# A change to a kernel

A Trainium2 kernel in raw Bass. Each change is traced through the code before it is run; then its result is given, and at the end why.

## The inputs

From the reference program:

~~~python
D_MODEL = 1024
BATCH = 1
SEQ = 256
DEPTH = 1
GRID_W = 64
CTX_LEN = 256
RMS_EPS = 1e-6
D_MIX = 2 * D_MODEL
HEAD_DIM = 64
SSD_WIDTH = D_MIX // 2
SSD_HEADS = SSD_WIDTH // HEAD_DIM
SSD_GROUPS = 4
SSD_HPG = SSD_HEADS // SSD_GROUPS
SSD_STATE = 128
SSD_CONV = 5
SSD_CHUNK = 128
SSD_CONV_DIM = SSD_WIDTH + 2 * SSD_GROUPS * SSD_STATE
HY_WIDTH = D_MIX - SSD_WIDTH
HY_HEADS = HY_WIDTH // HEAD_DIM
HY_ORDER = 2
HY_SHORT = 3
HY_EMB = 33
HY_BANDS = (HY_EMB - 1) // 2
HY_HIDDEN = 64
HY_TARGET = 1e-2
HY_FAST_DECAY = 0.3
HY_SLOW_DECAY = 1.5
HY_MAX_DECAY = math.log(HY_TARGET) / HY_FAST_DECAY
HY_MIN_DECAY = math.log(HY_TARGET) / HY_SLOW_DECAY
PEER_HEADS = 8
PEER_KEYS = 128
PEER_EXPERTS = PEER_KEYS * PEER_KEYS
PEER_TOPK = 16
PEER_DKEY = 256
PEER_BLOCK = 128
OFF_XBC = SSD_WIDTH
OFF_DT = OFF_XBC + SSD_CONV_DIM
OFF_HY = OFF_DT + 2 * SSD_HEADS
D_IN_PROJ = OFF_HY + (HY_ORDER + 1) * HY_WIDTH
DEPTH_2 = 2
CHUNK = 64
D_MIX_2 = D_MODEL
A_HEADS = 6
A_HEAD_DIM = 64
def setup_inputs(seed=0):
    out = dict(first_inputs(seed))
    for name, value in second_inputs(seed + 1).items():
        if name != "x":
            out[name + "_2"] = value
    return out
def setup_inputs(seed=0):
    import zlib
    import numpy as np
    out = dict(_drawn_inputs(seed))
    spreads = {}
    factors = {'ssd_d': 3.331,
     'ssd_norm': 3.019,
     'a_w_up_2': 7.981,
     'a_ln_b_2': 3.832,
     'a_v_down_2': 4.089,
     'a_v_up_2': 4.314,
     'c_ln_g_2': 3.414,
     'c_ln_b_2': 12.549}
    for name, (base, spread) in spreads.items():
        noise = np.random.default_rng([zlib.crc32(name.encode()), seed]).standard_normal(out[name].shape)
        drawn = base * np.exp(spread * noise) if base else spread * noise
        out[name] = jnp.asarray(drawn.astype(out[name].dtype))
    for name, factor in factors.items():
        out[name] = (out[name] * factor).astype(out[name].dtype)
    return out
~~~

## The kernel

This version passes the check below. Parts that the changes do not touch are left out, as marked.

~~~python
import math
from contextlib import ExitStack
import numpy as np
import concourse.bass as bass
from concourse import mybir
ACT = mybir.ActivationFunctionType
ALU = mybir.AluOpType
F32 = mybir.dt.float32
F32R = mybir.dt.float32r
I32 = mybir.dt.int32
U32 = mybir.dt.uint32
AX_X = mybir.AxisListType.X
P = 128
D = 1024
KD = D // P
T = 256
TT = T // P
EPS = 1e-6
BANK = 512
# ... lines 20 to 33 left out
AT = AW // P
# ... lines 35 to 44 left out
FD, FE, NE = 2816, 3584, 8
# ... lines 46 to 58 left out
class Constants:
    def __init__(self, cols, ident, ones, zero):
        self.cols, self.ident, self.ones, self.zero = cols, ident, ones, zero
# ... lines 62 to 75 left out
class Stage:
# ... lines 77 to 89 left out
        return self.stack.enter_context(self.nc.psum_tensor(f"{self.name}_{name}", shape, dtype))
    def sem(self, name):
# ... lines 92 to 97 stand in the diff
                x_tok, oT, fT, hT_hi, hT_lo, g1bc, g2bc, modT, xbcT, hyT, z_tok, dtT, tables):
    RING, SPLIT, GROUP = 8, 3, 4
# ... lines 100 to 116 left out
    with Stage(nc, "inp") as st:
# ... lines 118 to 139 left out
        pm = [ps(f"pm{n}", [P, BANK]) for n in range(2)]
# ... lines 141 to 143 left out
        ptx = (pt, pm[0])
        pcol = pc[:, 0:6 * KD * 2].rearrange("p (n j) -> p n j", j=2)
        pz = [[pm[0], pm[1]], [pc, pt]]
# ... lines 147 to 154 left out
        squared, mean_ready, root_ready, xn_ready, t_psum, t_read, mod_used, pm_read, col_psum, col_ready, gate_psum, gate_ready = (sem(n) for n in (
            "squared", "mean_ready", "root_ready", "xn_ready", "t_psum", "t_read", "mod_used", "pm_read", "col_psum", "col_ready",
# ... lines 157 to 165 left out
        with nc.Block() as block:
# ... lines 167 to 209 left out
            def _(pe):
# ... lines 211 to 286 left out
                pe.wait_ge(xn_ready, 1)
# ... lines 288 to 351 left out
            def _(act):
                act.dma_start(k.cols[:], cols).then_inc(cols_loaded, 16)
                act.dma_start(k.ident[:], ident).then_inc(ident_loaded, 16)
# ... lines 355 to 464 left out
            def _(dve):
# ... lines 466 to 526 left out
                i.then_inc(xn_ready, 1)
# ... lines 528 to 599 left out
def stage_ssd(nc, k, tables, norm, tri, xbcT, z_tok, dtT, xtok, ytok, oT):
# ... lines 601 to 604 left out
    with Stage(nc, "ssd") as st:
# ... lines 606 to 625 left out
        bank = [ps(f"p{n}", [P, BANK]) for n in range(RING)]
        pg, py, po = ps("pg", [P, BANK]), ps("py", [P, BANK]), ps("po", [P, 2, BANK])
        p0, prow = bank[2], bank[3]
# ... lines 629 to 638 left out
        with nc.Block() as block:
# ... lines 640 to 644 left out
            def _(pe):
                for s in range(4):
                    i = pe.transpose(p0[:, s * NDT:(s + 1) * NDT], dtT[:, s * P:(s + 1) * P], k.ident[0:NDT, 0:NDT])
                i.then_inc(dt_psum, 1)
                def hold(times, width=BANK):
                    for _ in range(times):
                        pe.matmul(py[:, 0:width], k.zero[:], xbcT[:, 0:2, :].rearrange("p c t -> p (c t)")[:, 0:width], start=True, stop=True, skip_group_check=True)
# ... lines 652 to 657 left out
                for n in range(10):
# ... lines 659 to 661 left out
                    for j in range(4):
                        src = (xbcT[:, (n % 2) * 4 + j, (n // 2) * P:(n // 2 + 1) * P] if n < 8 else
                               xbcT[:, 8 + j, (n - 6) * P:(n - 5) * P])
                        i = pe.transpose(bank[n % 2][:, j * P:(j + 1) * P], src, k.ident[:])
# ... lines 666 to 703 left out
                def sums_of(h):
                    if h >= RING:
                        pe.wait_ge(diff_ready, h - 2)
                    for j in range(2):
                        row = k.ident[32 * j:32 * j + HEADS, 32 * j + h + j:32 * j + h + j + 1].to_broadcast([HEADS, P])
                        i = pe.matmul(bank[(h + j) % RING][:], row, cumr[32 * j:32 * j + HEADS, :], start=True, stop=True)
                    i.then_inc(bc_psum, 1)
                def head_out(h):
# ... lines 712 to 716 left out
                    for l in range(TT):
                        terms = [(Mf, s, 0) for s in range(l + 1)] + [(Mb, s, 1) for s in range(l, TT)]
                        for n, (mat, s, d) in enumerate(terms):
                            i = pe.matmul(py[:, l * T + hh * HD:l * T + (hh + 1) * HD], mat[:, b, s, l * P:(l + 1) * P],
                                          xw[:, s, g, d, hh * HD:(hh + 1) * HD], start=n == 0, stop=n == len(terms) - 1, skip_group_check=True)
# ... lines 722 to 729 left out
                for h in range(HEADS):
# ... lines 731 to 736 left out
                    if h % HPG == 2 and g + 1 < GROUPS:
                        gates_of(g + 1)
# ... lines 739 to 744 stand in the diff
                    for j in range(4):
                        c = 2 * n + j // 2
# ... lines 747 to 752 stand in the diff
                act.activation(alog[:], tables["alog"][:], ACT.Exp).then_inc(al_ready, 1)
                def raw(n):
# ... lines 755 to 759 left out
                    act.activation(dst, bank[n % 2][:], ACT.Copy).then_inc(x_read, 1)
# ... lines 761 to 776 left out
                def shifted(h):
# ... lines 778 to 781 left out
                    for s in range(TT):
                        i = act.activation(tmp[:, h % 2, s], bank[h % RING][:, T:2 * T], ACT.Identity, bias=nacum[:, s, HEADS + h:HEADS + h + 1])
# ... lines 784 to 811 left out
                for n in range(4):
                    act.wait_ge(o_psum, n + 1)
                    act.activation(oT[:, 2 * n:2 * n + 2, :].rearrange("p c t -> p (c t)"), bank[n % 2][:], ACT.Copy).then_inc(o_read, 1)
# ... lines 815 to 956 left out
def stage_tail(nc, k, fbias, norm, dft, dftT, spectra, hyT, oT, x_src, w, gate, modT, x_tok, fT, ring, ring_loaded, wq):
    with Stage(nc, "hy") as st:
# ... lines 959 to 973 left out
        pA = [ps(f"pA{n}", [P, BANK]) for n in range(2)]
        pU = [ps(f"pU{n}", [P, 2, BANK]) for n in range(2)]
        pY = [ps(f"pY{n}", [P, BANK]) for n in range(2)]
        pm = pU
# ... lines 978 to 983 left out
        x_loaded, ws_loaded, mix_psum, x_ready, x_squared, x_mean, x_root, xn_ready, n_psum, n_read_dve, n_read_act = (sem(n) for n in (
            "x_loaded", "ws_loaded", "mix_psum", "x_ready", "x_squared", "x_mean", "x_root", "xn_ready", "n_psum", "n_read_dve", "n_read_act"))
# ... lines 986 to 988 left out
        with nc.Block() as block:
# ... lines 990 to 1016 left out
            def _(pe):
                def rows(n):
# ... lines 1019 to 1021 left out
                    for j in range(4):
                        i = pe.transpose(pA[n % 2][:, j * P:(j + 1) * P], hyT[:, what * 8 + half * 4 + j, a * P:(a + 1) * P], k.ident[:])
# ... lines 1024 to 1036 left out
                def inverse(s):
# ... lines 1038 to 1041 left out
                    for a in range(TT):
                        n = 0
                        for part, src in ((0, pr), (1, pq)):
                            for ft in range(2):
                                i = pe.matmul(pY[a][:], G[:, o, part, ft, a * P:(a + 1) * P], src[:, s % 2, ft], start=n == 0, stop=n == 3)
                                n += 1
# ... lines 1048 to 1053 stand in the diff
                forward(0, 1)
                pe.wait_ge(t_read, 4)
# ... lines 1056 to 1071 left out
                def products(a, h, conv):
                    for n in range(KD):
# ... lines 1074 to 1076 left out
                        wt = w_conv[h][:, n] if conv else w_ssd[:, n] if h == 0 else w_more[:, n] if n < 4 else w_ssd[:, KD + n - 4]
                        i = pe.matmul(pm[a][:, h], oT[:, kk, a * P:(a + 1) * P], wt, start=kk == 0, stop=kk == 2 * KD - 1)
# ... lines 1079 to 1084 stand in the diff
                            pe.wait_ge(n_read_dve if n == 0 else n_read_act, a)
                        for j in range(4):
                            kd = 4 * n + j
                            i = pe.transpose(pA[n][:, j * P:(j + 1) * P], xn[:, a, kd * P:(kd + 1) * P], k.ident[:])
# ... lines 1089 to 1095 left out
                for n in range(4):
# ... lines 1097 to 1099 left out
                    for j in range(4):
                        cc, a = 2 * n + j // 2, j % 2
                        i = pe.transpose(pA[n % 2][:, j * P:(j + 1) * P], v[:, a, cc * P:(cc + 1) * P], k.ident[:])
# ... lines 1103 to 1111 left out
            def _(act):
                for n in range(12):
# ... lines 1114 to 1116 left out
                    act.activation(dst[:, half * BANK:(half + 1) * BANK], pA[n % 2][:], ACT.Copy).then_inc(t_read, 1)
# ... lines 1118 to 1121 left out
                for n in range(4):
                    act.wait_ge(o_psum, n + 1)
                    act.activation(oT[:, KD + 2 * n:KD + 2 * n + 2, :].rearrange("p c t -> p (c t)"), pA[n % 2][:], ACT.Copy).then_inc(o_read, 1)
                def shifted(a):
                    act.wait_ge(n_psum, 2 * a + 2)
                    for j in range(4):
                        kd = 4 + j
                        i = act.activation(fT[:, kd, a * P:(a + 1) * P], pA[1][:, j * P:(j + 1) * P], ACT.Identity,
# ... lines 1130 to 1143 left out
            def _(dve):
# ... lines 1145 to 1166 left out
                def gated(s):
# ... lines 1168 to 1171 left out
                    for a in range(TT):
                        c.tick(dve.scalar_tensor_tensor(out=vb[:, a], in0=pY[a][:], scalar=1.0 / T, in1=vb[:, a], op0=ALU.mult, op1=ALU.add))
# ... lines 1174 to 1229 left out
                def scaled(a):
# ... lines 1231 to 1236 left out
                    dve.tensor_scalar(xn[:, a], x_tok[:, a], xrs[:, a:a + 1], None, ALU.mult).then_inc(xn_ready, 1)
# ... lines 1238 to 1257 left out
def stage_project_norm(nc, k, name, x_tok, outT, scale=None, modT=None, w=None, srcT=None, gate=None, out_tok=None, row=None, xn=None, x_src=None):
    kt = w.shape[2] if w is not None else 0
    with Stage(nc, name) as st:
# ... lines 1261 to 1268 left out
        pm = ps("pm", [P, TT, 2, BANK])
        pt = ps("pt", [P, 2, BANK])
        w_loaded, mix_psum, x_ready, squared, mean_ready, root_ready, xn_ready, t_psum, t_read, loaded, x_loaded, ch = (sem(n) for n in (
            "w_loaded", "mix_psum", "x_ready", "squared", "mean_ready", "root_ready", "xn_ready", "t_psum", "t_read", "loaded", "x_loaded", "chain"))
        with nc.Block() as block:
# ... lines 1274 to 1283 left out
            def _(pe):
# ... lines 1285 to 1290 left out
                if outT is not None:
                    pe.wait_ge(xn_ready, 1)
                    for n in range(KD // 2):
                        if n >= 2:
                            pe.wait_ge(t_read, n - 1)
                        for j in range(4):
                            kd, a = 2 * n + j // 2, j % 2
                            i = pe.transpose(pt[:, n % 2, j * P:(j + 1) * P], xn[:, a, kd * P:(kd + 1) * P], k.ident[:])
# ... lines 1299 to 1310 left out
            def _(dve):
# ... lines 1312 to 1314 left out
                for n in range(2 * TT if kt else 0):
# ... lines 1316 to 1318 left out
                    if gate is not None:
                        if n:
                            dve.wait_ge(x_ready, n)
                        c.link(dve.tensor_tensor(tmp[:], pm[:, a, h], gate[:, h * BANK:(h + 1) * BANK], ALU.mult))
                        dve.tensor_tensor(xs, xs, tmp[:], ALU.add).then_inc(x_ready, 1)
                    else:
                        dve.tensor_tensor(xs, pm[:, a, h], xs, ALU.add).then_inc(x_ready, 1)
# ... lines 1326 to 1342 left out
                i.then_inc(xn_ready, 1)
                if outT is None:
                    dve.wait_ge(xn_ready, 1)
# ... lines 1346 to 1356 left out
def stage_route(nc, k, wq, u, subkT, iota, fT, fh, fl, stash, G, stored, us, u_loaded, vs, values, v_loaded):
# ... lines 1358 to 1372 left out
    with Stage(nc, "route") as st:
# ... lines 1374 to 1390 left out
        pS, pT, pg = ps("pS", [P, 2, BANK]), ps("pT", [P, BANK]), ps("pg", [P, 2, 2, BANK])
# ... lines 1392 to 1396 left out
        with nc.Block() as block:
# ... lines 1398 to 1412 left out
            def _(pool):
                for c in range(T // GATE_RUN):
                    pool.wait_ge(g_read, (c + 1) * RUN)
# ... lines 1416 to 1421 stand in the diff
                    else:
                        pe.wait_ge(ul_ready, NUMBER[n] + 1)
                    if n >= 2:
                        pe.wait_ge(s_out, n - 1)
                    for kd in range(KD):
                        if n == 0 and kd % 4 == 0:
                            pe.wait_ge(f_ready, kd // 4 + 1)
                        if n in WHOLE:
                            m = pe.matmul(pS[:, n % 2, 0:T], us[:, n % RING, kd], fT[:, kd], start=kd == 0, stop=kd == KD - 1)
                            continue
                        half = NUMBER[n] % 2
                        for q, (w, x) in enumerate(((uh[:, half, kd], fh), (uh[:, half, kd], fl), (ul[:, half, kd], fh))):
                            m = pe.matmul(pS[:, n % 2, 0:T], w, x[:, kd], start=kd == 0 and q == 0, stop=kd == KD - 1 and q == 2)
# ... lines 1435 to 1444 left out
                def turn(a):
# ... lines 1446 to 1448 left out
                    for n, src in enumerate((e1, e2, gt.rearrange("p h k -> p (h k)"))):
                        i = pe.transpose(pT[:, n * P:(n + 1) * P], src, k.ident[:])
# ... lines 1451 to 1471 left out
            def _(act):
# ... lines 1473 to 1480 left out
                def out(n):
                    act.wait_ge(s_psum, n + 1)
                    if n < NQ:
                        act.activation(qT[:, n, :], pS[:, n % 2, 0:T], ACT.Copy).then_inc(s_out, 1)
                    else:
                        act.activation(stash[:, n - NQ], pS[:, n % 2, 0:T], ACT.Gelu).then_inc(s_out, 1)
# ... lines 1487 to 1632 left out
def stage_experts(nc, k, u, v, us, vs, v_loaded, fh, fl, stash, G, stored, g2bc, x_tok, row, ahead):
    RING, NJ, STEP = 4, PK, 8
    with Stage(nc, "exp") as st:
# ... lines 1636 to 1649 left out
        pS = ps("pS", [P, 2, BANK])
# ... lines 1651 to 1657 left out
        AHEAD, AHEAD_V = 2, RING
# ... lines 1659 to 1671 left out
        with nc.Block() as block:
# ... lines 1673 to 1720 left out
            def _(pe):
                pe.nop().then_inc(s_psum, AHEAD)
                pe.nop().then_inc(v_used, AHEAD_V)
                for a in range(TT):
                    for h in range(2):
                        pe.matmul(pO[:, a, h], k.zero[:], stash[:, 0:2], start=True, stop=False, skip_group_check=True)
                def scores(i, j):
# ... lines 1728 to 1730 left out
                    for kd in range(KD):
                        for q, (w, x) in enumerate(((uh[:, j % 2, kd], fh), (uh[:, j % 2, kd], fl), (ul[:, j % 2, kd], fh))):
                            m = pe.matmul(pS[:, j % 2, 0:T], w, x[:, kd], start=kd == 0 and q == 0, stop=kd == KD - 1 and q == 2)
                    m.then_inc(s_psum, 1)
                def piece(j, a, h):
                    ts, hs = slice(a * P, (a + 1) * P), slice(h * BANK, (h + 1) * BANK)
                    for w, x in ((ah, vh[:, j % RING, hs]), (ah, vl[:, j % RING, hs]), (al, vh[:, j % RING, hs])):
                        m = pe.matmul(pO[:, a, h], w[:, j % RING, ts], x, start=False, stop=False, skip_group_check=True)
# ... lines 1739 to 1747 left out
                def step(i, j, last, end=False):
                    if not last:
                        scores(i + (j + 1) // STEP, (j + 1) % STEP)
                    if end and j >= STEP - RING:
# ... lines 1752 to 1764 left out
                                    m = piece(late, 1, h)
                                m.then_inc(o_psum, 1)
# ... lines 1767 to 1772 stand in the diff
                def keys(i, j):
                    n = i * STEP + j - EARLY
# ... lines 1775 to 1781 left out
                def step(i, j, last, end=False):
# ... lines 1783 to 1788 left out
                    act.activation(ge[:, j % 2], pS[:, j % 2, 0:T], ACT.Gelu).then_inc(ge_ready, 1)
# ... lines 1790 to 1891 left out
def stage_norm_z(nc, k, l, x_tok, inverse, scale, w_a, w_b, w_c, up, v_down, v_up, pair_ones, masks, q_g, kv_g, zaT, zb, zc, vfirst, pre, ahead=None):
    RING, AHEAD, WIDE_AHEAD = 4, 2, 4
# ... lines 1894 to 1900 left out
    with Stage(nc, f"z{l}") as st:
# ... lines 1902 to 1925 left out
        pz = ps("pz", [P, AHEAD, BANK])
# ... lines 1927 to 1929 left out
        b_loaded, c_loaded, xn_ready, t_psum, hh_ready, hl_ready = (sem(n) for n in (
            "b_loaded", "c_loaded", "xn_ready", "t_psum", "hh_ready", "hl_ready"))
# ... lines 1932 to 1940 left out
        with nc.Block() as block:
# ... lines 1942 to 1962 left out
            def _(pool):
                pool.wait_ge(hl_ready, KD // 2)
                pool.memset(rst[:], 1.0).then_inc(zeroed, 1)
                pool.wait_ge(zeroed, 1)
                pool.memset(chunks(rst[:])[:, :, 0:1], 0.0).then_inc(zeroed, 1)
# ... lines 1968 to 1974 stand in the diff
                        i = pe.transpose((pt, pc)[n // 2][:, n % 2, j * P:(j + 1) * P], xn[:, a, kd * P:(kd + 1) * P], k.ident[:])
                    i.then_inc(t_psum, 1)
# ... lines 1977 to 1994 left out
                def spread_out():
                    pe.wait_ge(spread_ready, 1)
                    for j in range(AT):
                        for a in range(TT):
                            at = (a * AT + j) * P
                            i = pe.transpose(pt[:, j // 2, j % 2 * T + a * P:j % 2 * T + (a + 1) * P], spread[:, at:at + P], k.ident[:])
# ... lines 2001 to 2013 left out
                for n in range(ZT):
# ... lines 2015 to 2017 left out
                    for kd in range(KD):
                        if n == 0 and kd % 2 == 0:
                            pe.wait_ge(hl_ready, kd // 2 + 1)
                        for j, (a, b) in enumerate(((wh, hh), (wh, hl), (wl, hh))):
                            i = pe.matmul(pz[:, n % AHEAD, 0:T], a[:, n % AHEAD, kd], b[:, kd], start=kd == 0 and j == 0, stop=kd == KD - 1 and j == 2)
# ... lines 2023 to 2027 left out
                for u, (what, kd) in enumerate(UNITS):
# ... lines 2029 to 2037 left out
                    if l and u == 5:
# ... lines 2039 to 2044 stand in the diff
                    act.wait_ge(w_loaded[n % RING], 16 * (n // RING) + 16)
# ... lines 2046 to 2115 left out
                for n in range(ZT):
                    act.wait_ge(z_psum, n + 1)
                    act.wait_ge(za_ready, max(n - AHEAD + 2, 1))
                    act.activation(raw[:, n % AHEAD, 1:T + 1], pz[:, n % AHEAD, 0:T], ACT.Copy).then_inc(raw_ready, 1)
# ... lines 2120 to 2151 left out
            def _(dve):
# ... lines 2153 to 2155 left out
                if not ahead:
                    i.then_inc(xn_ready, 1)
# ... lines 2158 to 2256 left out
def stage_mixers(nc, k, l, w_uq, w_ukv, pos, invf, head_g, b_out_g, amask,
# ... lines 2258 to 2265 left out
    with Stage(nc, f"rw{l}") as st:
        sb, ps, sem = st.sb, st.ps, st.sem
        mk, po_ = pre["mk"], pre["po"]
        bd = {n: pre[n] for n in ("AT", "BT", "KT", "RT")} | {n: sb(n, [P, NM, CH]) for n in ("At", "Bh", "Kh", "V", "NT", "KA", "RB", "RK", "Tm", "TT", "W")}
# ... lines 2270 to 2290 left out
        sx, pT = (ap.rearrange("p (h t) -> p h t", t=T) for ap in (X, Y))
# ... lines 2292 to 2309 left out
        pA = [ps(f"p{n}", [P, BANK]) for n in range(2)]
# ... lines 2311 to 2334 left out
        with nc.Block() as block:
# ... lines 2336 to 2359 left out
            def _(pe):
                def side():
                    pe.wait_ge(q["m_qk_ready"], 1)
                    for n in (0, 3, 1, 4, 2, 5):
                        u = (0, 3, 1, 4, 2, 5).index(n)
                        if u >= 2:
                            pe.wait_ge(q["m_t_read"], u - 1)
                        for j in range(4):
                            h, a = 2 * n + j // 2, j % 2
                            i = pe.transpose(M[u % 2][0:BQK, j * P:(j + 1) * P], qk[:, a, h, :], k.ident[:])
                        i.then_inc(q["m_t_psum"], 1)
                        if u == 1:
                            pe.wait_ge(q["g_v_ready"], 1)
                            pe.wait_ge(q["g_masked"], 1)
                            for a in range(TT):
                                for gr in range(CG):
                                    at = a * CW + gr * CGD
                                    i = pe.matmul(pA[1][:, at:at + CGD], ws[:, gr], vc[:, a, gr * CGD:(gr + 1) * CGD], start=True, stop=True)
                            i.then_inc(q["g_sv_psum"], 1)
                        yield
                    for n in range(9):
                        if n >= 3:
                            values(n - 3)
                        if 2 <= n < 2 + BHEADS:
                            weights(n - 2)
                        if n < BHEADS:
                            scores(n)
                        yield
                        if n == 1:
                            pe.wait_ge(q["g_yn_ready"], 1)
                            for j in range(2):
                                for a in range(TT):
                                    at = (2 * j + a) * P
                                    i = pe.transpose(pA[0][:, at:at + P], y[:, a, j * P:(j + 1) * P], k.ident[:])
                            i.then_inc(q["g_t_psum"], 1)
                        yield
                        yield
# ... lines 2397 to 2403 left out
                def weights(h):
# ... lines 2405 to 2407 left out
                    pe.transpose(M[1][:, 0:P], sx[:, 2 * h, 0:P], k.ident[:])
                    for j in range(2):
                        i = pe.transpose(M[1][:, T + j * P:T + (j + 1) * P], sx[:, 2 * h + 1, j * P:(j + 1) * P], k.ident[:])
                    i.then_inc(q["m_pt_psum"], 1)
                def values(h):
# ... lines 2413 to 2417 left out
                    pe.matmul(pA[0][:, hs], pT[:, 2 * h, 0:P], v[:, 0, h, :], start=True, stop=True)
                    for j in range(2):
                        i = pe.matmul(pA[1][:, hs], pT[:, 2 * h + 1, j * P:(j + 1) * P], v[:, j, h, :], start=j == 0, stop=j == 1)
                    if h == BHEADS - 1:
                        i.then_inc(q["m_o_psum"], 1)
                for a in range(TT):
                    for j in range(3):
                        i = pe.transpose(M[a][:, j * P:(j + 1) * P], zb[:, a, j * P:(j + 1) * P], k.ident[:])
# ... lines 2426 to 2443 left out
                def fill(phase, lhs, rhs, *needs):
                    for p in range(AT):
# ... lines 2446 to 2454 left out
                        for c in range(NCH):
                            x = p * NCH + c
# ... lines 2457 to 2464 stand in the diff
                pe.wait_ge(q["diag_ready"], 1)
                fill("BH", "BT", "RK")
# ... lines 2467 to 2470 left out
                fill("RB", "BT", "RT")
                fill("RK", "KT", "RT")
# ... lines 2473 to 2479 stand in the diff
                for _ in attend:
                    pass
# ... lines 2482 to 2490 left out
                for ck in range(NCH):
                    if ck:
                        pe.wait_ge(q["s_read"], ck)
                        for p in range(AT):
                            for s in HALVES:
                                i = pe.matmul(pA[0][s, p * CH:(p + 1) * CH], bd["AT"][s, p * NCH + ck], S[s, p, ck], start=True, stop=True)
# ... lines 2497 to 2500 left out
                        if ck == NCH - 1:
                            pe.wait_ge(q["m_on_ready"], 1)
                            pe.wait_ge(q["bonus_read"], 1)
                            for a in range(TT):
                                for j in range(3):
                                    i = pe.transpose(M[a][:, j * P:(j + 1) * P], o[:, a, j * P:(j + 1) * P], k.ident[:])
                            i.then_inc(q["m_ot_psum"], 1)
                        pe.wait_ge(q["u_read"], ck)
                    if ck < NCH - 1:
                        for p in range(AT):
                            x = p * NCH + ck
                            for s in HALVES:
                                pe.matmul(pA[1][s, p * CH:(p + 1) * CH], bd["Bh"][s, x], bd["NT"][s, x], start=True, stop=False)
                            for s in HALVES:
                                i = pe.matmul(pA[1][s, p * CH:(p + 1) * CH], bd["Kh"][s, x], bd["V"][s, x], start=False, stop=True)
# ... lines 2516 to 2523 left out
                    if ck == 0:
                        pe.wait_ge(q["bonus_in"], 1)
                        pe.wait_ge(q["m_s_ready"], BHEADS)
                        pe.wait_ge(q["m_pt_read"], BHEADS)
# ... lines 2528 to 2539 stand in the diff
                for a in range(TT):
                    act.activation(cT[:, :, a * P:(a + 1) * P], M[a][:, 0:3 * P].rearrange("p (j t) -> p j t", t=P), ACT.Copy).then_inc(q["m_c_read"], 1)
# ... lines 2542 to 2568 left out
                for n in range(6):
                    next(lift)
                squared(0)
                keep_bank("AT", "At", 0)
                next(lift)
                keep_bank("AT", "At", 1)
                next(lift)
# ... lines 2576 to 2610 left out
                act.activation(oT[:, 2 * AT:KD, :].rearrange("p j t -> p (j t)"), pA[0][:], ACT.Copy).then_inc(q["g_out"], 1)
                for h in range(BHEADS):
                    act.wait_ge(q["m_pt_psum"], h + 1)
                    act.activation(pT[:, 2 * h, 0:P], M[1][:, 0:P], ACT.Copy)
                    act.activation(pT[:, 2 * h + 1, :], M[1][:, T:2 * T], ACT.Copy).then_inc(q["m_pt_read"], 1)
# ... lines 2616 to 2640 left out
            def _(dve):
# ... lines 2642 to 2652 left out
                        i = dve.tensor_copy(out, src)
                    i.then_inc(q["bank_read"], 1)
# ... lines 2655 to 2661 stand in the diff
                        dve.wait_ge(q["m_squared"], a + 1)
                        c.tick(dve.tensor_reduce(h1[:, a * NHH:(a + 1) * NHH], qs[:, a], AX_X, ALU.add))
# ... lines 2664 to 2703 left out
                    for gr in range(CG):
                        gs = slice(gr * CGD, (gr + 1) * CGD)
                        i = dve.scalar_tensor_tensor(out=y[:, :, gs], in0=pA[1][:].rearrange("p (a n) -> p a n", a=TT)[:, :, gs],
# ... lines 2707 to 2714 left out
                    for h in range(BHEADS):
# ... lines 2716 to 2728 left out
                        if h == 0:
                            dve.wait_ge(q["g_yroot_ready"], 1)
                            c.link(dve.reciprocal(y1[:], y3[:]))
                            for a in range(TT):
# ... lines 2733 to 2739 stand in the diff
                empty("BH", "Bh")
                dve.wait_ge(q["bank_read"], 2 * AT)
# ... lines 2742 to 2761 left out
                attend = side()
                empty("KA", "KA", mask=LT_)
                empty("RB", "RB", mask=LE_)
# ... lines 2765 to 2770 stand in the diff
                for _ in attend:
                    pass
# ... lines 2773 to 2775 left out
                for a in range(TT):
                    i = dve.tensor_tensor(o[:, a].rearrange("p (h n) -> p h n", n=BV), pA[a][:, 0:AW].rearrange("p (h n) -> p h n", n=BV),
# ... lines 2778 to 2784 left out
                for ck in range(NCH):
                    Z = bd["NT"][:].rearrange("p (j c) n -> p j c n", c=NCH)[:, :, ck]
                    if ck:
                        dve.wait_ge(q["u_psum"], ck)
                        dve.tensor_tensor(Z, pA[0][:, 0:AT * CH].rearrange("p (j n) -> p j n", n=CH), Z, ALU.add).then_inc(q["u_read"], 1)
# ... lines 2790 to 2801 left out
                    if ck < NCH - 1:
                        dve.wait_ge(q["s_psum"], ck + 1)
                        src = pA[1][:, 0:AT * CH].rearrange("p (j n) -> p j n", n=CH)
# ... lines 2805 to 2843 left out
def stage_omix_halves(nc, k, l, x_tok, oT, w, w_loaded, hT, xn, row, dense=None, choice=None):
    with Stage(nc, f"omix{l}") as st:
# ... lines 2846 to 2848 left out
        pm = [[ps(f"pm{a}{h}", [P, BANK]) for h in range(2)] for a in range(TT)]
        pt = [ps(f"pt{n}", [P, BANK]) for n in range(2)]
        mix_psum, x_ready, squared, mean_ready, root_ready, xn_ready, t_psum, t_read_dve, t_read_act, ch = (sem(n) for n in (
            "mix_psum", "x_ready", "squared", "mean_ready", "root_ready", "xn_ready", "t_psum", "t_read_dve", "t_read_act", "chain"))
        split = sem("split")
        if choice:
# ... lines 2855 to 2861 left out
        with nc.Block() as block:
            @block.sync
            def _(sp):
# ... lines 2865 to 2869 left out
                if choice:
                    for dst, src in choice["loads"]:
                        sp.dma_start(dst, src).then_inc(choice["loaded"], 16)
                    for a in range(TT):
                        sp.wait_ge(xn_ready, a + 1)
                        sp.dma_start(choice["tokens"][a * P:(a + 1) * P], xn[:, a]).then_inc(choice["tokens_stored"], 16)
# ... lines 2876 to 2881 stand in the diff
                            pe.wait_ge(t_read_dve, 2 * (a - 1) + n + 1)
                        elif a:
                            pe.wait_ge(t_read_dve if n == 0 else t_read_act, a)
                        for j in range(4):
                            kd = 4 * n + j
                            i = pe.transpose(pt[n][:, j * P:(j + 1) * P], xn[:, a, kd * P:(kd + 1) * P], k.ident[:])
                        i.then_inc(t_psum, 1)
                pe.wait_ge(w_loaded, 32)
                for n, (a, h) in enumerate(PIECES):
# ... lines 2891 to 2893 left out
                    for kd in range(KD):
                        if n == 0:
                            i = pe.matmul(pm[a][h][:], oT[:, kd, ts], w[:, h, kd], start=kd == 0, stop=kd == KD - 1)
# ... lines 2897 to 2900 left out
                        for x, (o, v) in enumerate(((oh, wh), (ol, wh), (oh, wl))):
                            i = pe.matmul(pm[a][h][:], o[:, kd, ts], v[:, at % SLOTS, kd % 2], start=kd == 0 and x == 0, stop=kd == KD - 1 and x == 2)
# ... lines 2903 to 2907 left out
                if choice:
                    pe.wait_ge(choice["loaded"], 16 * len(choice["loads"]))
                    pe.wait_ge(t_read_dve, 1)
                    pe.wait_ge(t_read_act, 1)
                    for kd in range(KD):
# ... lines 2913 to 2918 stand in the diff
                    if dense:
                        for n in range(2):
# ... lines 2921 to 2960 left out
            def _(dve):
                c = Chain(dve, ch)
                def added(n):
# ... lines 2964 to 2966 left out
                    dve.tensor_tensor(x_tok[:, a, hs], pm[a][h][:], x_tok[:, a, hs], ALU.add).then_inc(x_ready, 1)
                def normed(a):
# ... lines 2969 to 2975 left out
                    dve.scalar_tensor_tensor(out=xn[:, a], in0=x_tok[:, a], scalar=xrs[:, a:a + 1], in1=rowt[:],
                                             op0=ALU.mult, op1=ALU.mult).then_inc(xn_ready, 1)
# ... lines 2978 to 3014 left out
                if choice:
                    dve.wait_ge(l_psum, 1)
                    dve.tensor_copy(choice["lg"][:, 0], pl[:])
                kept(1)
def stage_moe(nc, k, choice, w, hT, xn, x_tok, rows, out):
# ... lines 3020 to 3033 left out
    with Stage(nc, "moe") as st:
# ... lines 3035 to 3044 left out
        st.sems += [choice["loaded"], choice["tokens_stored"]]
# ... lines 3046 to 3056 left out
        pB, pT, pX, pM = ps("pB", [P, 4, BANK]), ps("pT", [P, BANK]), ps("pX", [P, 2, BANK]), ps("pM", [P, BANK])
        pY = pB[:, 2:4]
# ... lines 3059 to 3080 left out
        with nc.Block() as block:
# ... lines 3082 to 3115 left out
            def _(pe):
# ... lines 3117 to 3205 left out
                def last(p):
# ... lines 3207 to 3210 left out
                    for n, (a, h) in enumerate(OUTPUTS):
                        bank = pB[:, n] if n < 2 else pX[:, n - 2]
                        pe.matmul(bank, Pg[:, a], y[:, h * BANK:(h + 1) * BANK], start=True, stop=True).then_inc(o_psum, 1)
                passes(pe, one, last)
            @block.scalar
            def _(act):
# ... lines 3217 to 3234 left out
                def turned(p, g):
                    act.wait_ge(t_psum, p * GROUPS + g + 1)
                    act.activation(ah[:], pT[:], ACT.Copy).then_inc(ah_ready, 1)
                def outputs(p):
# ... lines 3239 to 3241 left out
                    act.activation(y[:].rearrange("p (h n) -> p h n", h=2), pY[:], ACT.Identity, scale=tokg[:, 1:2]).then_inc(y_ready, 1)
# ... lines 3243 to 3261 left out
                def last(p):
                    act.wait_ge(used, AHEAD_USED + p * PASS)
                    act.wait_ge(y_free, p + 1)
                    act.activation(y[:, 0:BANK], pY[:, 0], ACT.Copy).then_inc(yl_act, 1)
# ... lines 3266 to 3293 left out
            def _(dve):
# ... lines 3295 to 3374 left out
                def turned(p, g):
                    dve.wait_ge(ah_ready, p * GROUPS + g + 1)
                    dve.tensor_tensor(al[:], pT[:].rearrange("p (b t) -> p b t", t=P), ah[:], ALU.subtract).then_inc(al_ready, 1)
# ... lines 3378 to 3427 left out
                def last(p):
# ... lines 3429 to 3434 left out
                    dve.tensor_copy(y[:, BANK:2 * BANK], pY[:, 1]).then_inc(yl_dve, 1)
# ... lines 3436 to 3441 left out
def stage_ffn(nc, k, wg, wu, wd, x_tok, inverse, early):
    NS, RING = wg.shape[0], 4
    NB = (NS - 1) // RING
    AHEAD = 2
    with Stage(nc, "dense") as st:
# ... lines 3447 to 3454 left out
        pS = ps("pS", [P, 2, 2, T])
# ... lines 3456 to 3466 left out
        with nc.Block() as block:
# ... lines 3468 to 3484 left out
            def _(pe):
                pe.nop().then_inc(s_psum, AHEAD)
                pe.nop().then_inc(d_used, AHEAD)
                for a in range(TT):
                    for h in range(2):
                        pe.matmul(pO[:, a, h], k.zero[:], x_tok[:, 0, 0:BANK], start=True, stop=False, skip_group_check=True)
                def up(i, j):
# ... lines 3492 to 3494 left out
                    for b in range(2):
                        for kd in range(KD):
                            for q, (w, x) in enumerate(((uh[:, j % 2, b, kd], hh), (uh[:, j % 2, b, kd], hl), (ul[:, j % 2, b, kd], hh))):
                                m = pe.matmul(pS[:, j % 2, b], w, x[:, kd], start=kd == 0 and q == 0, stop=kd == KD - 1 and q == 2)
                    m.then_inc(s_psum, 1)
                def step(i, j, last):
# ... lines 3501 to 3505 left out
                    for a in range(TT):
                        ts = slice(a * P, (a + 1) * P)
                        for h in range(2):
                            hs = slice(h * BANK, (h + 1) * BANK)
                            for w, x in ((ah, dh[:, j % 2, hs]), (ah, dl[:, j % 2, hs]), (al, dh[:, j % 2, hs])):
                                m = pe.matmul(pO[:, a, h], w[:, j % 2, ts], x, start=False, stop=False, skip_group_check=True)
                            if last and (a, h) != (TT - 1, 1):
                                m.then_inc(o_psum, 1)
# ... lines 3514 to 3519 stand in the diff
                def weights(i, j):
                    act.wait_ge(u_loaded[j], i * 32 + 32)
                    act.wait_ge(s_psum, i * RING + j + 1)
                    act.activation(uh[:, j % 2], us[:, j], ACT.Copy).then_inc(uh_ready, 1)
                def step(i, j, last):
# ... lines 3525 to 3532 left out
                    act.activation(sg[:, j % 2], pS[:, j % 2, 0], ACT.Silu).then_inc(sg_ready, 1)
# ... lines 3534 to 3543 left out
            def _(dve):
# ... lines 3545 to 3549 left out
                def step(i, j, last):
# ... lines 3551 to 3557 left out
                    dve.tensor_tensor(at[:], pS[:, j % 2, 1], sg[:, j % 2], ALU.mult).then_inc(ch, 1)
# ... lines 3559 to 3577 left out
def host_arrays(inputs):
# ... lines 3579 to 3611 left out
    out = dict(x=i["x"], ctx=i["ctx"], cols=np.ascontiguousarray(cols), ident=np.eye(P, dtype=np.float32), sel=sel,
# ... lines 3613 to 3697 left out
        def keep(stack, name, shape, side=None):
# ... lines 3699 to 3709 left out
def first_block(nc, k, a, keep, seam, x_tok, ahead):
    with ExitStack() as block:
        g2bc, fT = keep(block, "g2bc", [P, D]), keep(seam, "fT", [P, KD, T], "right")
        with ExitStack() as mixer:
            g1bc, modT, oT = keep(mixer, "g1bc", [P, D]), keep(mixer, "modT", [P, 6 * KD, 2]), keep(mixer, "oT", [P, 2 * KD, T])
            ring_loaded = [nc.alloc_semaphore(f"key_ring_loaded{n}") for n in range(4)]
            with ExitStack() as inputs, ExitStack() as ssd_in:
# ... lines 3717 to 3724 left out
                tables["loaded"] = nc.alloc_semaphore("ssd_tables")
# ... lines 3726 to 3745 left out
def second_layer(nc, k, l, a, keep, seam, carried, x_tok, inverse, both, out, ahead):
    g = {n[:-1]: v for n, v in a.items() if n.endswith(str(l))}
    heads = ExitStack()
    w_loaded = nc.alloc_semaphore(f"w_out_loaded{l}")
# ... lines 3750 to 3765 left out
    with ExitStack() as ffn:
# ... lines 3767 to 3777 left out
        choice = None
        if l:
            choice = {"rw": keep(ffn, "choice_rw", [P, KD, NE]), "tid": keep(ffn, "choice_tid", [P, 1]), "io": keep(ffn, "choice_io", [P, P]),
                      "tr": keep(ffn, "choice_tr", [P, P]), "lg": keep(ffn, "choice_lg", [P, TT, NE]), "loaded": nc.alloc_semaphore("choice_loaded"),
# ... lines 3782 to 3808 left out
~~~

## The check

Each version is built for the chip and then run in the instruction-level simulator with its race detector on. The run must end, and the outputs must be finite and agree with the reference within bounds. A version can fail by a data race, a semaphore race, a deadlock, NaN or inf, wrong values, a read of memory that it has not written, or a refusal by the build. The simulator fills memory that was never written with NaN and refuses most reads of bytes that still belong to an earlier tile.

## Change 1, to the kernel above

~~~diff
--- before.py
+++ after.py
@@ -92,6 +92,9 @@
         s = self.nc.alloc_semaphore(f"{self.name}_{name}")
         self.sems.append(s)
         return s
+def keep_busy(pe, k, out, times):
+    for _ in range(times):
+        pe.matmul(out[:, 0:P], k.zero[:], k.ident[:], start=True, stop=True, skip_group_check=True)
 ROUND = 1.5 * 2 ** 23
 TWO_PI = (6.28125, 0.0019350051879882812, 3.0199159819074e-07)
 def stage_front(nc, k, cols, ident, x, ctx, w_mod, b_mod, sel, w_tiles, w_z, w_dt, zposT, w1, w2, w3, decay, dft, spectra,
@@ -739,6 +742,8 @@
                     if h % HPG == 1:
                         off_of(g)
                 for n in range(4):
+                    if n == 0:
+                        keep_busy(pe, k, bank[3], 12)
                     pe.wait_ge(o_ready, n + 1)
                     if n >= 2:
                         pe.wait_ge(o_read, n - 1)
@@ -747,6 +752,7 @@
                         l = j % 2
                         i = pe.transpose(bank[n % 2][:, j * P:(j + 1) * P], y[:, l, c * P:(c + 1) * P], k.ident[:])
                     i.then_inc(o_psum, 1)
+                keep_busy(pe, k, bank[3], 5)
             @block.scalar
             def _(act):
                 act.wait_ge(loaded, 48)
@@ -1048,6 +1054,7 @@
                     i.then_inc(y_psum, 1)
                 for n in range(4):
                     rows(n)
+                keep_busy(pe, k, pY[0], 4)
                 pe.wait_ge(F_loaded[0], 16)
                 pe.wait_ge(t_read, 2)
                 forward(0, 0)
@@ -1079,6 +1086,8 @@
                     if conv:
                         i.then_inc(mix_psum, 1)
                 def normed(a):
+                    if a:
+                        keep_busy(pe, k, pY[0], 14)
                     pe.wait_ge(xn_ready, a + 1)
                     for n in range(2):
                         if a:
@@ -1416,6 +1425,7 @@
                     pool.dma_start(G[c], tiles[c % 2]).then_inc(stored[c % 2], 16)
             @block.tensor
             def _(pe):
+                keep_busy(pe, k, pT, 16)
                 def scores(n):
                     if n in WHOLE:
                         pe.wait_ge(u_loaded[n % RING], (n // RING + 1) * 16)
@@ -1767,6 +1777,7 @@
                         return
                     values(i, j)
                 columns(pe, values, lambda: scores(NE_, 0), step)
+                keep_busy(pe, k, pS[:, 0, T:BANK], 36)
             @block.scalar
             def _(act):
                 act.nop().then_inc(ge_ready, AHEAD)
@@ -1968,7 +1979,8 @@
             @block.tensor
             def _(pe):
                 if not ahead:
-                    pe.wait_ge(xn_ready, 1)
+                    keep_busy(pe, k, pz[:, 0], 6)
+                pe.wait_ge(xn_ready, 1)
                 for n in range(KD // 2):
                     for j in range(4):
                         kd, a = 2 * n + j // 2, j % 2
@@ -2039,6 +2051,7 @@
                         values()
                     if l and u == 7:
                         values_up()
+                keep_busy(pe, k, pz[:, 0], 12 if l else 8)
             @block.scalar
             def _(act):
                 def high(n):
@@ -2457,8 +2470,9 @@
                             for s in HALVES:
                                 i = pe.matmul(pB[n % 4][s, c * CH:(c + 1) * CH], bd[lhs][s, x], unit[s] if rhs is None else centre[s] if rhs == "centre" else bd[rhs][s, x], start=True, stop=True)
                         i.then_inc(q["bank_psum"], 1)
-                        next(attend, None)
-                attend = iter(())
+                        for _ in range(at_once if p % at_once == at_once - 1 else 0):
+                            next(attend, None)
+                attend, at_once = iter(()), 1
                 fill("AB", "AT", "BT")
                 fill("NT", "BT", "AT")
                 attend = lifted()
@@ -2473,7 +2487,7 @@
                 for n in range(LEVELS):
                     fill(f"W{n}", "NT", "Tm", f"T{n - 1}" if n else "RK")
                     if n == 0:
-                        attend = side()
+                        attend, at_once = side(), AT
                     if n < LEVELS - 1:
                         fill(f"M{n}", "TT", "W", f"W{n}")
                     fill(f"T{n}", "W", "TT", f"W{n}")
@@ -2528,12 +2542,14 @@
                         for j in range(AT):
                             i = pe.matmul(BONUS[j], po_[:], t1[:, j, :], start=True, stop=True)
                         i.then_inc(q["bonus_psum"], 1)
+                keep_busy(pe, k, pA[1], 7)
                 for p in range(AT):
                     pe.wait_ge(q["yn_ready"], p + 1)
                     for c in range(NCH):
                         for s in HALVES:
                             i = pe.matmul(pB[p][s, c * CH:(c + 1) * CH], bd["TT"][s, p * NCH + c], unit[s], start=True, stop=True)
                     i.then_inc(q["yt_psum"], 1)
+                keep_busy(pe, k, pA[1], 8)
             @block.scalar
             def _(act):
                 act.wait_ge(q["m_c_psum"], 1)
@@ -2655,7 +2671,8 @@
                 def empty(phase, dst, mask=None, add=False):
                     for p in range(AT):
                         evict(phase, dst, p, mask, add)
-                        next(attend, None)
+                        for _ in range(at_once if p % at_once == at_once - 1 else 0):
+                            next(attend, None)
                 def side():
                     hp = lambda ap: ap.rearrange("p a h n -> p (a h) n")
                     for a in range(TT):
@@ -2733,7 +2750,7 @@
                                 i = dve.scalar_tensor_tensor(out=y[:, a], in0=y[:, a], scalar=y1[:, a:a + 1], in1=cg[:], op0=ALU.mult, op1=ALU.mult)
                             i.then_inc(q["g_yn_ready"], 1)
                         yield
-                attend = iter(())
+                attend, at_once = iter(()), 1
                 empty("AB", "Tm", mask=LV1)
                 empty("NT", "NT", mask=LT_)
                 idb = unit.unsqueeze(1).to_broadcast([P, NM, CH])
@@ -2765,6 +2782,7 @@
                 empty("RK", "RK", mask=LE_)
                 for n in range(LEVELS):
                     empty(f"W{n}", "W", mask=4 + n)
+                    at_once = AT
                     if n < LEVELS - 1:
                         empty(f"M{n}", "Tm", add=True)
                     empty(f"T{n}", "TT", add=True)
@@ -2876,6 +2894,8 @@
             @block.tensor
             def _(pe):
                 def turned(a):
+                    if a:
+                        keep_busy(pe, k, pm[0][0], 8 if choice else 12)
                     pe.wait_ge(xn_ready, a + 1)
                     for n in range(2):
                         if a and dense:
@@ -2913,6 +2933,7 @@
                         i = pe.matmul(pl[:], hT[:, kd, 0:P], choice["rw"][:, kd], start=kd == 0, stop=kd == KD - 1)
                     i.then_inc(l_psum, 1)
                 turned(1)
+                keep_busy(pe, k, pm[0][0], 6)
             @block.scalar
             def _(act):
                 def kept(a):
@@ -3514,6 +3535,7 @@
                     m.then_inc(d_used, 1)
                 up(0, 0)
                 steps(pe, step)
+                keep_busy(pe, k, pS[:, 0, 0], 12)
             @block.scalar
             def _(act):
                 act.nop().then_inc(uh_ready, 1)
~~~

### Trace

1. The diff by hunk.
- `keep_busy`: `times` matmuls of `k.zero` by `k.ident` into `out[:, 0:P]`, `start=True`, no semaphore.
- ssd: 12 fillers on `bank[3]` before the `o_ready` wait, 5 at the end.
- tail: 4 on `pY[0]` after `rows`, 14 in `normed(1)`.
- route: 16 on `pT` at the head of the PE stream.
- experts: 36 on `pS[:, 0, T:BANK]` at the end.
- norm_z: 6 on `pz[:, 0]` when `not ahead`; `pe.wait_ge(xn_ready, 1)` leaves the `if`; 8 or 12 on `pz[:, 0]` at the end.
- mixers: `at_once` regroups `next(attend)` on PE and DVE; 7 and 8 fillers on `pA[1]`.
- omix: 8 or 12 on `pm[0][0]` in `turned(1)`, 6 at the end.
- ffn: 12 on `pS[:, 0, 0]` at the end.

2. Operands. `out[:, 0:P]` is 128 fp32 columns in PSUM, inside one bank, in every call; `pS[:, 0, T:BANK]` and `pS[:, 0, 0]` are [128, 256]. `k.ident` is loaded in the front stage by `act.dma_start(k.ident[:], ident)`. The dtype and the writer of `k.zero` are left out; it is already the stationary operand of `hold` in ssd, so it is written before any filler. Whether the pairing with `k.ident` builds is not shown.

3. The indentation in norm_z. Old PE code:
`if not ahead:` / `pe.wait_ge(xn_ready, 1)`.
New code: `if not ahead:` holds only `keep_busy(pe, k, pz[:, 0], 6)`, and `pe.wait_ge(xn_ready, 1)` stands at the outer level, so it is emitted on every call.
The producer on DVE is unchanged: `if not ahead:` / `i.then_inc(xn_ready, 1)`. The semaphore is local to the stage: `b_loaded, c_loaded, xn_ready, ... = (sem(n) ...)`, allocated by `alloc_semaphore(f"{self.name}_{name}")`.
With `ahead` falsy: DVE raises it to 1, PE passes; same as before plus fillers.
With `ahead` truthy: the printed increment is skipped, the value stays 0 and PE waits for 1.

4. Is there another increment when `ahead` is set? The printed lines of this stage name `xn_ready` three times: allocation, the PE wait, the guarded increment. The old wait and the increment carry the same guard, which is the pattern of a pair switched off together. No printed line raises it with `ahead` set.

5. Is `stage_norm_z` ever called with a truthy `ahead`? The call is left out. The signatures show `first_block(..., x_tok, ahead)`, `stage_experts(..., row, ahead)`, `second_layer(..., out, ahead)` and `stage_norm_z(..., pre, ahead=None)`: an `ahead` value is passed from the first block's experts stage into the second layers, which fits `xn` being prepared by the preceding stage for at least one `l`. On that call PE stops at its first instruction. The transposes never run, `i.then_inc(t_psum, 1)` never fires, so `hl_ready` is not reached, and `pool.wait_ge(hl_ready, KD // 2)` (4) blocks as well. That is a hang independent of timing, provided the run gets as far as that stage.

6. The earlier stages come first. ssd, `bank[3]` = `prow`, and `sums_of` writes `bank[(h + j) % RING]`. The last readers are the per-head ACT and DVE reads of `bank[h % RING]`; with 16 heads and a ring of 4, bank 3 is last used by h = 15. The 12 fillers follow the head loop on PE. `head_out(15)` consumes `Mf`, `Mb`, built from those reads, and its waits (lines 712 to 716) are left out; if it waits for the finished matrices, the readers of bank 3 are done. The output loop reads `bank[n % 2]` only, banks 0 and 1, so the final 5 fillers meet no reader. A race here depends on unseen waits.

7. tail, `pY[0]`. First call: before any `inverse`, nothing has written or read `pY[0]`; the next `inverse` matmul has `start=n == 0` and, by the Trainium skill, PSUM — Partial Sum Buffer, matmuls start and complete in program order. Second call, in `normed(1)`: the reader is `gated(s)` on DVE. `normed(0)` has passed `pe.wait_ge(xn_ready, 1)`, raised by `scaled(0)` from `x_tok` after the mix, which needs `oT` from the gated `v`. The read is complete through that chain.

8. route, `pT`: written at stage start, before `turn` first writes it and before any reader is released. `pT` is its own [P, BANK] tensor. Overlap with the previous stage's PSUM readers rests on the block boundary, which is left out.

9. experts, `pS[:, 0, T:BANK]`: columns 256 to 383 of the bank whose columns 0 to 255 ACT reads in `ge[:, j % 2]`. The same skill page warns that different columns of one bank still collide, so ordering is needed. The last even j read feeds `ah`, `al`, which `piece(j, ...)` consumes on PE before `columns` returns; the waits are left out, but the data chain puts the Gelu read ahead of the fillers. `pO` is not touched.

10. ffn, `pS[:, 0, 0]`: bank 0, read by ACT's Silu and by `dve.tensor_tensor(at[:], pS[:, j % 2, 1], ...)` for even j. With `RING` 4, the last step's `j` is not printed. In either parity `at` feeds `ah`, `al`, used by that step's matmuls into `pO`, so both reads precede the fillers.

11. norm_z fillers on `pz[:, 0]`. Head: before the first z matmul, no reader yet. Tail: ACT reads `pz[:, n % AHEAD, 0:T]` and raises `raw_ready`; whether the `UNITS` loop waits on something derived from the last even n is in lines left out.

12. omix, `pm[0][0]`: read by `added(0)`, which feeds `normed(0)` and `xn_ready` 1; `turned(0)` waits for that before `turned(1)`. Whether `pl` aliases this bank is left out; if so, the fillers would meet `dve.tensor_copy(choice["lg"][:, 0], pl[:])`.

13. mixers, `at_once`. With `AT` = 3 (three transposes per `a`), p = 0, 1 give 0 steps and p = 2 gives 3; the total per phase stays 3. PE: `fill("W0")` runs with 1, then 3. DVE: `empty("W0")` runs with 1, then 3. Both engines postpone side work to the end of a phase, after that phase's `bank_psum` and `bank_read` increments, so main waits are met no later in program order. The fillers on `pA[1]`: the last DVE read is at ck = NCH-2, and trip NCH-1 waits `q["s_read"]` >= NCH-1; the `o` read precedes `m_on_ready`. Both waits come before the fillers.

14. Weighing. The unguarded `pe.wait_ge(xn_ready, 1)` against a guarded increment blocks on every schedule once `ahead` is truthy, and the signatures point to such a call. The possible races in ssd (step 6) and experts (step 9) come earlier but rest on unseen waits and appear closed by data chains; those of steps 11 and 12 are only possible. The forecast is a deadlock at the head of the PE stream in `stage_norm_z`.

Verdict before the run: it deadlocks (chance of passing: 10 in 100).

### Result

The version deadlocked.

~~~text
DeadlockException: Deadlock detected!
simulate(): machine quiescent with 61 timeline(s) still parked — deadlock:
  core 0 I-10330: parked on SemWait { wait: SyncWait { sync_type: semaphore, id: 113, ant_name: Some("z0_t_psum"), wait_mode: sem_ge_imm, wait_value: Some(1), wait_reg: None }, receive_overhead_ns: 8 }
  core 0 I-10497: parked on SemWait { wait: SyncWait { sync_type: semaphore, id: 114, ant_name: Some("z0_hh_ready"), wait_mode: sem_ge_imm, wait_value: Some(1), wait_reg: None }, receive_overhead_ns: 7 }
[cut]
~~~

## Trying a fix

Steps 3 to 5 found it: I-10330 parks on z0_t_psum for 1, which the blocked PE transposes should raise; I-10497 parks on z0_hh_ready for 1, likely downstream. The z0 prefix fits `ahead` set at l = 0. The rest of the message is cut.

~~~diff
--- before.py
+++ after.py
@@ -1981,5 +1981,5 @@
                 if not ahead:
                     keep_busy(pe, k, pz[:, 0], 6)
-                pe.wait_ge(xn_ready, 1)
+                    pe.wait_ge(xn_ready, 1)
                 for n in range(KD // 2):
                     for j in range(4):
~~~

With the wait back under `if not ahead:`, it is emitted exactly when DVE raises `xn_ready`, and the transposes start without it otherwise. All fillers stay. The patch adds no count or space, but the later mixers, `omix`, `moe` and `dense` stages may not have run yet: the regrouped `attend` steps and the fillers on `pz[:, 0]` and `pm[0][0]` rest partly on left-out waits. The printed data chains make a second fault unlikely. Chance of passing: 88 in 100.

The patched version passed the check.

The run confirms that the restored guard ends the hang; the patched version was not run on a chip. The patch cures the fault and gives up none of the change's fillers: the six on `pz[:, 0]` stay where the diff put them, under `if not ahead:`. It adds no order. The fillers and the `at_once` regrouping passed together, so no run proves any of those hunks alone. The other hunks move no semaphore wait out of a guard, so no printed place needs the same mending.

## Why change 1 failed

The rule comes from the code: wherever a wait is emitted, increments that reach its count must be emitted too. Before the change the wait and the increment stood under the same `if not ahead:`, one on PE and one on DVE, and that pairing protected them. A chip would hang too (not run): the Trainium skill, Debugging Trainium Hangs, lists unsatisfiable semaphore waits as a cause of hangs.

The trace in hindsight. Step 3 decided it: unguarded wait, guarded increment. Step 5 inferred a truthy `ahead` from signatures. The two runs settle it: with `ahead` falsy the failing and the patched version emit the same instructions, so a call with `ahead` set was reached. Steps 6, 8, 9, 11 and 12 rested on left-out lines. The patched version keeps those fillers and passed, so the simulator found no race there.

To carry over. When a change moves a semaphore wait or a matching `then_inc` into or out of an `if`, as a line inserted at the `if` can do, check for each value of the flag that wherever the wait is emitted, enough increments are emitted to meet it.
